# A change to a kernel

A Trainium2 kernel in Tile. Each change is traced through the code before it is run; then its result is given, and at the end why.

## The inputs

From the reference program:

~~~python
D_MODEL = 2048
BATCH = 1
SEQ = 1024
DEPTH = 1
D_MIX = D_MODEL
D_BRANCH = D_MIX // 4
RWKV_HEAD = 64
RWKV_HEADS = D_BRANCH // RWKV_HEAD
RWKV_LORA_W = 64
RWKV_LORA_A = 64
RWKV_GN_EPS = 64e-5
ATT_HEAD = 64
ATT_Q_HEADS = D_BRANCH // ATT_HEAD
ATT_KV_HEADS = 2
ATT_GROUP = ATT_Q_HEADS // ATT_KV_HEADS
WINDOW = 128
ATT_BLOCK = WINDOW
NEG_INF = -1e30
POOL_WINDOWS = (2, 4, 8, 16)
POOL_GROUPS = len(POOL_WINDOWS)
POOL_CH = D_BRANCH // POOL_GROUPS
SGU_CHUNK = 128
SGU_GROUPS = 4
SGU_CH = D_BRANCH // SGU_GROUPS
LN_EPS = 1e-5
NORM_EPS = 1e-6
A_COLS = 3 * D_BRANCH + RWKV_LORA_W + RWKV_LORA_A
B_COLS = D_BRANCH + 2 * ATT_KV_HEADS * ATT_HEAD
C_COLS = D_BRANCH
D_COLS = 2 * D_BRANCH
G_COLS = D_MIX
D_IN = A_COLS + B_COLS + C_COLS + D_COLS + G_COLS
SPLITS = (A_COLS, A_COLS + B_COLS, A_COLS + B_COLS + C_COLS, A_COLS + B_COLS + C_COLS + D_COLS)
kernel_name = 'hybrid_parallel_rwkv7_swa_pool_sgu'
_first_inputs = setup_inputs
~~~

## The kernel

This version passes the check below. Parts that the changes do not touch are left out, as marked.

~~~python
import math
from contextlib import ExitStack
import numpy as np
import concourse.bass as bass
import concourse.tile as tile
from concourse import mybir
F32 = mybir.dt.float32
F32R = mybir.dt.float32r
I32 = mybir.dt.int32
AF = mybir.ActivationFunctionType
ALU = mybir.AluOpType
AX = mybir.AxisListType
PSUM = bass.MemoryType.PSUM
DRAM = bass.MemoryType.DRAM
P = 128
D = 2048
KT = D // P
T = 512
NHALF = 2
MT = 47
# ... lines 21 to 34 stand in the diff
CSTEP = C * C + C
BLOCKS = 2 * NC * CSTEP
VECS = ["shift_mu", "rwkv_w0", "rwkv_a0", "rwkv_k_k", "rwkv_k_a", "rwkv_r_k", "rwkv_ln_w", "rwkv_ln_b",
# ... lines 38 to 44 stand in the diff
        self.n = 0
        self.ahead = {}
        def pool(name, bufs, **kw):
            return es.enter_context(tc.tile_pool(name=name, bufs=bufs, **kw))
        self.cp = pool("const", 1)
        self.gp = pool("gen", 78)
        self.wrp = pool("wraw", 3)
        self.whp = pool("whi", 3)
        self.wlp = pool("wlo", 3)
        self.sm = pool("small", 4)
        self.fp = pool("fsub", 1)
        self.dp = pool("scratch", 2, space=DRAM)
        self.dpc = pool("blocks", 1, space=DRAM)
        self.ps_pj = pool("ps_pj", 2, space=PSUM)
        self.ps_pr = pool("ps_pr", 2, space=PSUM)
        self.ps_ch = pool("ps_ch", 1, space=PSUM)
        self.ps_y = pool("ps_y", 1, space=PSUM)
        self.ps_ot = pool("ps_ot", 2, space=PSUM)
        warm = self.tile(self.sm, [P, 1], "warm")
        self.nc.vector.memset(warm, 0.0)
        self.nc.scalar.activation(out=warm, in_=warm, func=AF.Square)
        self.constants()
    def tile(self, pl, shape, tag, dt=F32):
        self.n += 1
        return pl.tile(list(shape), dt, tag=tag, name=f"{tag}{self.n}")
    def g(self, shape=(P, T), dt=F32):
        return self.tile(self.gp, shape, "g", dt)
    def ps(self, pl, shape=(P, T)):
        return self.tile(pl, shape, pl.name)
    def const(self, name, shape, src=None, queue=None, dt=F32):
        t = self.cp.tile(list(shape), dt, name=name)
        if src is not None:
            (queue or self.nc.gpsimd).dma_start(out=t, in_=src)
        return t
    def constants(self):
        nc, A = self.nc, self.A
        self.sv = self.const("sv", [P, sum(VCOLS)], A["vecs"], nc.scalar)
        off = 0
        v = {}
        for name, n in zip(VECS, VCOLS):
# ... lines 85 to 87 left out
        cb = self.const("shapes", [P, sum(n for _, n in SHAPES)], A["shapes"])
        off = 0
        for name, n in SHAPES:
            setattr(self, name, cb[:, off:off + n])
            off += n
        self.rcnt = self.rcnt.rearrange("p (g t) -> p g t", g=4)
        self.ones = self.const("ones", [P, 1])
        nc.vector.memset(self.ones, 1.0)
        self.cmask = self.const("cmask", [P, T])
        nc.vector.memset(self.cmask, 1.0)
        nc.vector.memset(self.cmask.rearrange("p (c t) -> p c t", t=C)[:, :, 0:1], 0.0)
        self.sink = self.const("sink", [P, 8], A["attn_sinks"].partition_broadcast(P))
        drv = self.const("drv", [P, 13 + 6 * 4])
        self.omm = drv[:, 0:13]
        nc.vector.tensor_scalar(out=self.omm, in0=v["shift_mu"], scalar1=-1.0, scalar2=1.0, op0=ALU.mult, op1=ALU.add)
        dv = [drv[:, 13 + 4 * i:17 + 4 * i] for i in range(6)]
        self.w0h, self.a0h, self.nkk, self.hkk, self.hka, self.omh = dv
        for o, i, m in ((self.w0h, "rwkv_w0", 0.5), (self.a0h, "rwkv_a0", 0.5), (self.nkk, "rwkv_k_k", -1.0),
                        (self.hkk, "rwkv_k_k", 0.5), (self.hka, "rwkv_k_a", 0.5)):
            nc.vector.tensor_scalar(out=o, in0=v[i], scalar1=m, scalar2=None, op0=ALU.mult)
        nc.vector.tensor_scalar(out=self.omh, in0=self.hka, scalar1=-1.0, scalar2=1.0, op0=ALU.mult, op1=ALU.add)
        self.carry = self.const("carry", [P, 13])
        self.state = self.const("state", [P, 4, HD])
# ... lines 111 to 119 stand in the diff
        v_ = self.nc.vector
        v = self.tile(self.sm, [P, n], "nv")
        v_.tensor_scalar(out=v, in0=x, scalar1=scale, scalar2=eps, op0=ALU.mult, op1=ALU.add)
        y = self.tile(self.sm, [P, n], "ny")
        v_.tensor_scalar(out=y.bitcast(I32), in0=v.bitcast(I32), scalar1=1, scalar2=None, op0=ALU.logical_shift_right)
        v_.tensor_scalar(out=y.bitcast(I32), in0=y.bitcast(I32), scalar1=-1, scalar2=0x5F3759DF,
                         op0=ALU.mult, op1=ALU.add)
        for _ in range(3):
            a = self.tile(self.sm, [P, n], "na")
            v_.tensor_tensor(out=a, in0=y, in1=y, op=ALU.mult)
            v_.scalar_tensor_tensor(out=a, in0=a, scalar=-0.5, in1=v, op0=ALU.mult, op1=ALU.mult)
            y2 = self.tile(self.sm, [P, n], "ny")
            v_.scalar_tensor_tensor(out=y2, in0=a, scalar=1.5, in1=y, op0=ALU.add, op1=ALU.mult)
            y = y2
        return y
    def split(self, raw, hi, lo):
        self.nc.scalar.copy(out=hi, in_=raw)
        self.nc.vector.tensor_tensor(out=lo, in0=raw, in1=hi.bitcast(F32), op=ALU.subtract)
    def x_load(self, hf, k):
        x = self.g()
        (self.nc.gpsimd if hf else self.nc.sync).dma_start(out=x, in_=self.A["xT"][hf, :, k * T:(k + 1) * T])
        return x
    def x_square(self, k, x, accs):
        nc = self.nc
        i = k % len(accs)
        if k < len(accs):
            nc.scalar.activation(out=accs[i], in_=x, func=AF.Square)
            return
        sq = self.g()
        nc.scalar.activation(out=sq, in_=x, func=AF.Square)
        (nc.vector if i else nc.gpsimd).tensor_tensor(out=accs[i], in0=accs[i], in1=sq, op=ALU.add)
    def x_rstd(self, hf, accs):
        nc = self.nc
        p = self.ps(self.ps_ot)
        for j in range(4):
            for i, acc in enumerate(accs):
                nc.tensor.matmul(p[:, j:j + 1], acc[:, j * P:(j + 1) * P], self.ones, start=i == 0,
                                 stop=i == len(accs) - 1)
        rs = self.rsqrt(p[:, 0:4], 4, 1.0 / D, RMS_EPS)
        yield
        p = self.ps(self.ps_ot)
        for j in range(4):
            nc.tensor.matmul(p[:, j * P:(j + 1) * P], rs[:, j:j + 1].to_broadcast([P, P]), self.ident, start=True, stop=True)
        self.rstd[hf] = self.g()
        nc.scalar.copy(out=self.rstd[hf], in_=p)
    def first_half(self):
# ... lines 166 to 168 left out
        for k in range(KT):
            if k in (0, 4):
                self.ahead[12, k // 4] = self.w_load(12, k // 4)
            with self.tc.high_priority():
                xs.append(self.x_load(0, k))
        for k in range(KT):
            with self.tc.high_priority():
                hi, lo = self.g(dt=F32R), self.g(dt=F32R)
                w = self.v["pre_norm_w"][:, k:k + 1]
                nc.scalar.activation(out=hi, in_=xs[k], func=AF.Copy, scale=w)
                nc.vector.scalar_tensor_tensor(out=lo, in0=xs[k], scalar=w, in1=hi.bitcast(F32),
                                               op0=ALU.mult, op1=ALU.subtract)
            self.h.append((hi, lo))
# ... lines 182 to 185 left out
        for m, pl in ((12, self.ps_pj), (0, self.ps_pj), (4, self.ps_pr), (8, self.ps_pr)):
            self.ahead[m] = self.proj(m, pl)
            if m == 4:
                for _ in rstd:
                    pass
    def x_stats(self, hf):
        accs, xs = [self.g()], []
        for k in range(KT + 4):
            if k < KT:
                xs.append(self.x_load(hf, k))
            if k >= 4:
                self.x_square(k - 4, xs.pop(0), accs)
            if k % 2:
                yield
        yield from self.x_rstd(hf, accs)
    def second_half(self):
        nc = self.nc
        h, xs = [], []
        for k in range(KT + 2):
            if k < KT:
                xs.append(self.x_load(1, k))
            if k >= 2:
                x, hi, lo = xs.pop(0), self.g(dt=F32R), self.g(dt=F32R)
# ... lines 209 to 211 left out
                h.append((hi, lo))
            yield
        self.h = h
    def w_load(self, m, half):
        with self.tc.high_priority():
            raw = self.tile(self.wrp, [P, 2, T], "wr")
            self.nc.sync.dma_start(out=raw.rearrange("p a b -> p (a b)"),
                                   in_=self.A["w_in"][m, :, half * 1024:(half + 1) * 1024])
        return raw
    def proj(self, m, pl=None):
        nc = self.nc
        p = self.ps(pl or self.ps_pj)
        for half in range(2):
            raw = self.ahead.pop((m, half), None) or self.w_load(m, half)
            for q in range(2):
                with self.tc.high_priority():
                    hi = self.tile(self.whp, [P, 4, P], "wh", F32R)
# ... lines 229 to 237 left out
    def gate(self, j, branch):
        nc = self.nc
        pg = yield 31 + j
        th = self.g()
        nc.scalar.activation(out=th, in_=pg, func=AF.Tanh, scale=0.5)
        nc.vector.scalar_tensor_tensor(out=th, in0=th, scalar=1.0, in1=pg, op0=ALU.add, op1=ALU.mult)
        nc.vector.scalar_tensor_tensor(out=th, in0=th, scalar=0.5, in1=branch, op0=ALU.mult, op1=ALU.mult)
        self.y[j] = th
    def shift(self, pz, m, out):
        nc = self.nc
        mu = self.v["shift_mu"][:, m:m + 1]
        t1 = self.g()
        nc.scalar.activation(out=t1, in_=pz, func=AF.Identity, scale=self.omm[:, m:m + 1])
        nc.vector.scalar_tensor_tensor(out=out[:, 1:T], in0=pz[:, 0:T - 1], scalar=mu, in1=t1[:, 1:T],
                                       op0=ALU.mult, op1=ALU.add)
        nc.vector.scalar_tensor_tensor(out=out[:, 0:1], in0=self.carry[:, m:m + 1], scalar=mu, in1=t1[:, 0:1],
                                       op0=ALU.mult, op1=ALU.add)
        nc.vector.tensor_copy(out=self.carry[:, m:m + 1], in_=pz[:, T - 1:T])
    def lora_in(self):
        nc = self.nc
        lo = self.g()
        self.shift((yield 12), 12, lo)
        self.wup = self.g()
        nc.sync.dma_start(out=self.wup, in_=self.A["wup"])
        self.lt = self.g()
        nc.scalar.activation(out=self.lt[0:64], in_=lo[0:64], func=AF.Tanh)
        nc.vector.tensor_copy(out=self.lt[64:128], in_=lo[64:128])
    def head_rows(self, d, h):
        d = d[h * NC * CSTEP:(h + 1) * NC * CSTEP].rearrange("(c r) -> c r", r=CSTEP)[:, 0:C * C]
        return d.rearrange("c (s t) -> s c t", t=C)
# ... lines 268 to 286 stand in the diff
        nc.scalar.activation(out=tha, in_=pa, func=AF.Tanh, scale=0.5, bias=col(self.a0h))
        nc.vector.tensor_scalar(out=lw, in0=lw, scalar1=-0.5 * DECAY, scalar2=-0.5 * DECAY, op0=ALU.mult, op1=ALU.add)
        cum = self.g()
        nc.vector.tensor_tensor_scan(out=cum, data0=self.cmask, data1=lw, initial=0.0, op0=ALU.mult, op1=ALU.add)
        E = self.g([P, NC, C + 1])
        nc.gpsimd.memset(E[:, :, 0:1], 1.0)
        nc.scalar.activation(out=E[:, :, 1:C + 1], in_=v3(cum), func=AF.Exp)
        e1, e2 = E[:, :, 1:C + 1], E[:, :, 0:C]
        e3 = self.g()
        nc.scalar.activation(out=e3, in_=cum, func=AF.Exp, scale=-1.0)
        f = self.g()
# ... lines 298 to 312 stand in the diff
            bk.append(b)
            qs = slice(q * 256, q * 256 + 256)
            for h in range(2):
                ob, ok = slice(C * h, C * h + C), slice(C * (1 - h), C * (2 - h))
                nc.vector.tensor_tensor(out=b[H[h], :, ob], in0=v3(g1[:, qs])[H[h]], in1=v3(fa[:, qs])[H[h]], op=ALU.mult)
                nc.vector.tensor_tensor(out=b[H[h], :, ok], in0=v3(g1[:, qs])[H[h]], in1=v3(f[:, qs])[H[h]], op=ALU.mult)
        comb = [[self.g([P, 4, 2 * C]) for q in range(2)] for h in range(2)]
        for h in range(2):
            for q in range(2):
                qs, cs = slice(q * 256, q * 256 + 256), slice(q * 4, q * 4 + 4)
                nc.vector.scalar_tensor_tensor(out=comb[h][q][H[h], :, 0:C], in0=v3(k[:, qs])[H[h]],
                                               scalar=self.nkk[H[h], hp:hp + 1], in1=e2[H[h], cs],
                                               op0=ALU.mult, op1=ALU.mult)
# ... lines 326 to 345 stand in the diff
            pq = [self.ps(self.ps_pr, [P, 4, P]) for h in range(2)]
            for c in range(4):
                for h in range(2):
# ... lines 349 to 380 stand in the diff
            return t.rearrange("p c (b i u) -> p c b i u", b=2, i=2)[:, :, :, i]
        def pairs(lhsT, rhs, i):
            p = self.ps(self.ps_pr, [P, NC, 2, 16])
            r = part(rhs, i)
            for c in range(NC):
                for h in range(2):
                    nc.tensor.matmul(p[H[h], c], lhsT[H[h], c], r[H[h], c], start=True, stop=True)
            return p
# ... lines 389 to 394 stand in the diff
            for h in range(2):
                nc.tensor.matmul(p[lo_[h], c], TAT[lo_[h], c, 0:32], Q[lo_[h], c, 0:16], start=True, stop=True)
        pt = pairs(Q, TAT, 1)
        T32, TT = TA, TAT
        for h in range(2):
            nc.vector.tensor_tensor(out=T32[lo_[h], :, 0:16], in0=p[lo_[h]], in1=TA[lo_[h], :, 0:16], op=ALU.add)
        nc.vector.tensor_tensor(out=part(TT, 1), in0=pt, in1=part(TAT, 1), op=ALU.add)
        yield
        Q2 = self.g([P, NC, 32])
        p = self.ps(self.ps_pr, [P, NC, 32])
        for c in range(NC):
            for h in range(2):
# ... lines 407 to 508 stand in the diff
        kd, vt = [self.g(), self.g()], self.g([P, 4, P])
        q = []
        for j in range(4):
            p = yield 13 + j
            t = self.g()
            nc.scalar.activation(out=t, in_=p, func=AF.Copy, scale=HD ** -0.5)
            q.append(t)
        p = yield 17
        for g in range(2):
            nc.scalar.copy(out=kd[g][H[g]], in_=p[H[g]])
            nc.sync.dma_start(out=kd[g][H[1 - g]], in_=kd[g][H[g]])
        p = yield 18
        vs = self.g()
        nc.scalar.copy(out=vs, in_=p)
        p = self.ps(self.ps_ot, [P, 4, P])
        for b in range(4):
            nc.tensor.transpose(p[:, b], vs[:, b * P:(b + 1) * P], self.ident)
        nc.scalar.copy(out=vt, in_=p)
        yb = [self.g() for _ in range(4)]
        sink = self.sink.rearrange("p (g a x) -> p g x a", g=2, x=2)
        def scores(b, g, k0):
            sc = []
            px = [self.ps(self.ps_ot, [P, 2, 2 * WIN]) for x in range(2)]
            for a in range(2):
                if b == 0 and hf:
                    for x in range(2):
                        nc.tensor.matmul(px[x][:, a, 0:WIN], q[2 * g + a][H[x], 0:P], self.kprev[g][H[x]], start=True, stop=True)
                for x in range(2):
                    qb = q[2 * g + a][H[x], b * P:(b + 1) * P]
                    if b:
                        nc.tensor.matmul(px[x][:, a], qb, kd[g][H[x], (b - 1) * P:(b + 1) * P], start=True, stop=True)
                    else:
                        nc.tensor.matmul(px[x][:, a, WIN:], qb, kd[g][H[x], 0:P], start=True, stop=True)
            for x in range(2):
                p = px[x]
                s = self.g([P, 2, 2 * WIN])
                for a in range(2):
                    slope = 2.0 ** -(4 * g + 2 * a + x + 1)
                    nc.vector.scalar_tensor_tensor(out=s[:, a, k0:], in0=self.dist[:, k0:], scalar=-slope,
                                                   in1=p[:, a, k0:], op0=ALU.mult, op1=ALU.add)
                sc.append(s)
            mx = self.tile(self.sm, [P, 2, 2], "mx")
            for x in range(2):
                nc.vector.tensor_reduce(out=mx[:, x], in_=sc[x][:, :, k0:], axis=AX.X, op=ALU.max)
            nm = self.tile(self.sm, [P, 2, 2], "nm")
            nc.vector.tensor_tensor(out=nm, in0=mx, in1=sink[:, g], op=ALU.max)
            es = self.tile(self.sm, [P, 2, 2], "es")
            nc.vector.tensor_tensor(out=es, in0=sink[:, g], in1=nm, op=ALU.subtract)
            nc.vector.tensor_scalar(out=nm, in0=nm, scalar1=-1.0, scalar2=None, op0=ALU.mult)
            nc.scalar.activation(out=es, in_=es, func=AF.Exp)
            den = self.tile(self.sm, [P, 2, 2], "den")
            for x in range(2):
                for a in range(2):
                    nc.scalar.activation(out=sc[x][:, a, k0:], in_=sc[x][:, a, k0:], func=AF.Exp, bias=nm[:, x, a:a + 1],
                                         accum_out=den[:, x, a:a + 1])
            nc.vector.tensor_tensor(out=den, in0=den, in1=es, op=ALU.add)
            nc.vector.reciprocal(out=den, in_=den)
# ... lines 566 to 570 left out
        def weighted(b, g, k0, sc):
            pT = []
            for kb in range(2):
                if k0 and not kb:
                    continue
                p = self.ps(self.ps_ot, [P, 2, 2, P])
                for x in range(2):
                    for a in range(2):
                        nc.tensor.transpose(p[:, x, a], sc[x][:, a, kb * WIN:(kb + 1) * WIN], self.ident)
# ... lines 580 to 641 left out
    def gating_unit(self):
# ... lines 643 to 665 left out
        for c in range(4):
            st = self.tile(self.sm, [P, 6], "bn")
            nc.vector.bn_stats(out=st, in_=vn[c])
            nc.vector.bn_aggr(out=mv[:, c], in_=st)
        rs = self.rsqrt(mv[:, :, 1], 4, 1.0, LN_EPS)
# ... lines 671 to 690 left out
            raw = self.tile(self.wrp, [P, 2, T], "wr")
# ... lines 692 to 702 left out
    def split_y(self):
        hi, lo = self.g(dt=F32R), self.g(dt=F32R)
        self.split(self.y[OUT_ORDER[len(self.y_split)]], hi, lo)
        self.y_split.append((hi, lo))
    def out_evac(self, p, pwb, ssq):
        t, junk = self.g(), self.g()
        self.nc.scalar.activation(out=junk, in_=p, func=AF.Square, accum_out=ssq)
        self.nc.vector.tensor_tensor(out=t, in0=p, in1=pwb, op=ALU.mult)
        return t
    def out_proj(self, hf, back=None):
        nc = self.nc
        last = hf == NHALF - 1
        ssq = self.tile(self.sm, [P, 4, 4], "ssq")
        y = self.y_split
        while len(y) < KT:
            self.split_y()
        o = [[None] * 4 for _ in range(4)]
        for cb in range(4):
            pwb = self.g()
            nc.gpsimd.dma_start(out=pwb, in_=self.A["post_norm_w"][cb * T:(cb + 1) * T].partition_broadcast(P))
            if last and cb == 3:
                break
            p = [self.ps(self.ps_pj if m < 2 else self.ps_pr) for m in range(4)]
            for i in range(KT // 2):
                with self.tc.high_priority():
                    hi = [self.tile(self.whp, [P, T], "wh", F32R) for _ in range(2)]
                    lo = [self.tile(self.wlp, [P, T], "wl", F32R) for _ in range(2)]
# ... lines 730 to 733 left out
                if back is not None:
                    next(back, None)
# ... lines 736 to 740 left out
        if not last:
            for _ in back:
# ... lines 743 to 745 left out
        for i in range(KT // 2):
            hi, lo = [self.g(dt=F32R) for _ in range(2)], [self.g(dt=F32R) for _ in range(2)]
            self.out_weights(3, i, hi, lo)
            w += zip(hi, lo)
        for m in range(4):
            p = self.ps(self.ps_pj)
# ... lines 752 to 754 left out
            rs = self.post_rstd(ssq[:, m:m + 1], 1)
            for cb in (3, 2, 0, 1):
                self.residual(hf, m, cb, o[m][cb], rs[:, 0:1])
    def post_rstd(self, ssq, n):
        s = self.tile(self.sm, [P, n], "ss")
        self.nc.vector.tensor_reduce(out=s, in_=ssq, axis=AX.X, op=ALU.add)
        return self.rsqrt(s, n, 1.0 / D, RMS_EPS)
    def residual(self, hf, m, cb, o, rs):
        nc = self.nc
        rows, cols = slice(hf * T + m * P, hf * T + (m + 1) * P), slice(cb * T, (cb + 1) * T)
        if o is None:
            o = self.g()
            nc.gpsimd.dma_start(out=o, in_=self.dram_o[m, cb])
        x = self.g()
        nc.gpsimd.dma_start(out=x, in_=self.A["x"][rows, cols])
        nc.vector.scalar_tensor_tensor(out=o, in0=o, scalar=rs, in1=x, op0=ALU.mult, op1=ALU.add)
        nc.sync.dma_start(out=self.out[rows, cols], in_=o)
    def finish(self, hf, ssq):
        rs = self.post_rstd(ssq, 4)
        for m in range(4):
# ... lines 775 to 785 stand in the diff
            yield from self.gate(j + i, y[i])
    def mixers(self, hf, back, start):
        self.y, self.y_split, fed = [None] * KT, [], 1
        done = object()
        class Run:
            def __init__(r, gen):
                r.gen, r.want = gen, next(gen, done)
            def proj(r):
                p = self.ahead.pop(r.want, None) or self.proj(r.want)
# ... lines 795 to 798 left out
                r.want = r.gen.send(p)
            def step(r):
                if r.want is None:
                    r.want = next(r.gen, done)
        def feed(r):
            try:
                r.proj()
            except StopIteration:
                r.want = done
        lora = Run(self.lora_in())
        feed(lora)
        rw, nxt, tick = [], 0, 0
        rest, later = [], [lambda: self.gated(4, self.attention(hf)), lambda: self.gated(8, self.pooling(hf)),
# ... lines 812 to 818 stand in the diff
                if isinstance(r.want, int):
                    lead = r
                    break
            if lead is None and later:
                rest.append(Run(later.pop(0)()))
                lead = rest[-1]
            if lead is not None:
                fed += 1
                if fed >= MT:
# ... lines 828 to 834 stand in the diff
                for _ in range(2):
                    r.step()
            for r in rest:
                r.step()
            if tick >= start:
                next(back, None)
        for _ in back:
            pass
    def run(self):
        self.first_half()
        zero = self.g()
# ... lines 846 to 853 stand in the diff
        self.out_proj(1)
def shape_constants():
    s, t = np.arange(64)[:, None], np.arange(64)[None]
    p = np.arange(P)
    f = np.float32
    c = {}
    c["ident"] = np.eye(P)
    c["bones"] = p[:, None] // 64 == p[None] // 64
    c["mki"] = np.tile(np.concatenate([t > s, t >= s], 1), (2, 1))
    c["m32"] = np.tile((s // 32 == t // 32) & (s % 32 < 16) & (t % 32 >= 16), (2, 1))
# ... lines 864 to 872 stand in the diff
    x = a["x"][0]
    r["x"] = np.ascontiguousarray(x)
    r["xT"] = np.ascontiguousarray(x.T.reshape(KT, P, NHALF, T).transpose(2, 1, 0, 3)).reshape(NHALF, P, KT * T)
    r["w_in"] = np.ascontiguousarray(a["w_in"][0].reshape(KT, P, MT, P).transpose(2, 1, 0, 3)).reshape(MT, P, KT * P)
    r["w_out"] = np.ascontiguousarray(a["w_out"][0].reshape(KT, P, 4, T)[OUT_ORDER].transpose(2, 1, 0, 3)).reshape(4, P, KT * T)
    r["vecs"] = np.concatenate([a[n][0].reshape(-1, P).T for n in VECS], 1)
    r["wup"] = np.concatenate([a["rwkv_w_up"][0], a["rwkv_a_up"][0]], 0)
    r["pool_w"] = np.ascontiguousarray(a["pool_w"][0].transpose(1, 0, 2))
    r["sgu_w"] = np.ascontiguousarray(a["sgu_w"][0].transpose(2, 0, 1))
    r["sgu_b"] = np.ascontiguousarray(a["sgu_b"][0])
    r["attn_sinks"] = np.ascontiguousarray(a["attn_sinks"][0])
    r["post_norm_w"] = np.ascontiguousarray(a["post_norm_w"][0])
    return {k: np.ascontiguousarray(v) for k, v in r.items()}
OUT_ORDER = [4 + j for j in range(12)] + [0, 1, 2, 3]
def kernel(**inputs):
    import concourse.bacc as bacc
    from concourse.bass_utils import run_bass_kernel_spmd
    nc = bacc.Bacc("TRN2", target_bir_lowering=False, num_devices=1)
    arrays = lay_out(inputs)
    aps = {k: nc.dram_tensor(f"in_{k}", v.shape, mybir.dt.from_np(v.dtype), kind="ExternalInput").ap()
# ... lines 893 to 899 left out
~~~

## The check

Each version is built for the chip and then run in the instruction-level simulator with its race detector on. The run must end, and the outputs must be finite and agree with the reference within bounds. A version can fail by a data race, a semaphore race, a deadlock, NaN or inf, wrong values, a read of memory that it has not written, or a refusal by the build. The simulator fills memory that was never written with NaN and refuses most reads of bytes that still belong to an earlier tile. Tile gives a tile its slot at its first write; tiles of one tag take their slots in the order in which the code first writes them, while other ready work may be reordered; a deadlock over slots is found when the kernel is built. The race detector takes semaphore waits and drains, with what follows from them, as order. Queue order serves between TensorE's matmuls and transposes, except in the row-tile case below; on another engine it does not order a compute instruction's write after an earlier compute instruction's read, whatever the distance. It also counts as data races, when nothing orders them, two engines on one PSUM bank and 32-partition quadrant, reads included; two matmuls from different row tiles of one tiling mode into one bank and quadrant; and two Pool instructions in which different Q7 cores both read or both write the same 16 partitions, the cores being counted from each operand's start partition. A wait on an engine's compute instruction covers its earlier compute instructions. Most reads of SBUF or PSUM bytes last written under another tensor's name are refused, padding included.

## Change 1, to the kernel above

~~~diff
--- before.py
+++ after.py
@@ -21,14 +21,14 @@
 HD = 64
 C = 64
 NC = T // C
-NHP = 4
+NQD = 2
 WIN = 128
 DECAY = math.exp(-0.5)
 GN_EPS = 64e-5
 LN_EPS = 1e-5
 RMS_EPS = 1e-6
 HALF = (slice(0, 64), slice(64, 128))
-PERIOD = 10
+PERIOD = 18
 DMA_STEPS = 4
 EARLY = 4
 YB = 4
@@ -38,7 +38,7 @@
         "pool_scale", "sgu_norm_w", "pre_norm_w"]
 VCOLS = [13, 4, 4, 4, 4, 4, 4, 4, 4, 4, 16]
 POOL_W = (2, 4, 8, 16)
-SHAPES = [("ident", P), ("bones", P), ("mki", P), ("m32", C), ("dist", 2 * WIN), ("rcnt", 64), ("triu", P)]
+SHAPES = [("ident", P), ("bones", P), ("mki", P), ("m32", C), ("dist", 2 * WIN), ("rcnt", 64), ("triu", P), ("eye2", HD)]
 class Layer:
     def __init__(self, tc, es, A, out):
         self.tc, self.nc, self.A, self.out = tc, tc.nc, A, out
@@ -111,9 +111,9 @@
         self.pcarry = self.const("pcarry", [P, 4, 16])
         for t in (self.carry, self.state, self.pcarry):
             nc.gpsimd.memset(t, 0.0)
-        self.dram_t = [[self.dpc.tile([BLOCKS], F32, name=f"dt{i}{j}") for j in range(2)] for i in range(2)]
+        self.dram_t = [[self.dpc.tile([2 * BLOCKS], F32, name=f"dt{i}{j}") for j in range(2)] for i in range(2)]
         self.dram_o = self.dpc.tile([4, 4, P, T], F32, name="dram_o")
-        self.t16 = self.const("t16", [64, 16, 16], A["eye16"])
+        self.t16 = self.const("t16", [P, 16, 16], A["eye16"])
         self.kprev = [self.const(f"kprev{i}", [P, WIN]) for i in range(2)]
         self.vprev = self.const("vprev", [P, P])
     def rsqrt(self, x, n, scale, eps):
@@ -268,19 +268,25 @@
     def diagonal(self, d):
         d = d.rearrange("(i r) -> i r", r=CSTEP // 4)[:, 0:16 * C]
         return d.rearrange("i (s t) -> i s t", t=C)[:, :, 0:16]
-    def rwkv_prep(self, hp):
+    def rwkv_scores(self, hp):
         nc, H = self.nc, HALF
         col = lambda v: v[:, hp:hp + 1]
         v3 = lambda t: t.rearrange("p (c t) -> p c t", t=C)
         r, k, v = self.g(), self.g(), self.g()
         self.shift((yield hp), hp, r)
         self.shift((yield 4 + hp), 4 + hp, k)
-        self.shift((yield 8 + hp), 8 + hp, v)
-        yield
+        sq = self.g()
+        nc.scalar.activation(out=sq, in_=k, func=AF.Square, scale=col(self.v["rwkv_k_k"]))
+        pn = self.ps(self.ps_pr)
+        nc.tensor.matmul(pn, self.bones, sq, start=True, stop=True)
         pw = self.ps(self.ps_pr)
         nc.tensor.matmul(pw, self.wup[0:64, hp * P:hp * P + P], self.lt[0:64, :], start=True, stop=True)
+        rn = sq
+        nc.vector.tensor_scalar(out=rn, in0=pn, scalar1=1e-24, scalar2=None, op0=ALU.max)
+        nc.vector.reciprocal(out=rn, in_=rn)
         pa = self.ps(self.ps_pr)
         nc.tensor.matmul(pa, self.wup[64:128, hp * P:hp * P + P], self.lt[64:128, :], start=True, stop=True)
+        self.shift((yield 8 + hp), 8 + hp, v)
         lw = self.g()
         nc.scalar.activation(out=lw, in_=pw, func=AF.Tanh, scale=0.5, bias=col(self.w0h))
         tha = self.g()
@@ -298,15 +304,13 @@
         nc.vector.tensor_scalar(out=f, in0=tha, scalar1=col(self.hka), scalar2=col(self.omh), op0=ALU.mult, op1=ALU.add)
         fa = self.g()
         nc.scalar.activation(out=fa, in_=tha, func=AF.Identity, scale=col(self.hkk), bias=col(self.hkk))
-        sq = self.g()
-        nc.scalar.activation(out=sq, in_=k, func=AF.Square, scale=col(self.v["rwkv_k_k"]))
+        nc.gpsimd.tensor_tensor(out=fa, in0=fa, in1=rn, op=ALU.mult)
         kp = self.g()
         nc.vector.tensor_tensor(out=kp, in0=k, in1=f, op=ALU.mult)
         rk = self.g()
         nc.gpsimd.tensor_tensor(out=rk, in0=r, in1=kp, op=ALU.mult)
         g1 = self.g()
         nc.vector.tensor_tensor(out=g1, in0=k, in1=e3, op=ALU.mult)
-        yield
         bk = []
         for q in range(2):
             b = self.g([P, 4, 2 * C])
@@ -326,20 +330,8 @@
                 nc.gpsimd.tensor_tensor(out=comb[h][q][H[h], :, C:2 * C], in0=v3(r[:, qs])[H[h]], in1=e1[H[h], cs],
                                         op=ALU.mult)
         yield
-        pss = self.ps(self.ps_pr)
-        for c in range(NC):
-            for h in range(2):
-                nc.tensor.matmul(pss[H[h], c:c + 1], sq[H[h], c * C:c * C + C], self.bones[H[h], C * h:C * h + 1],
-                                 start=True, stop=True)
-        r2 = self.tile(self.sm, [P, NC], "r2")
-        nc.vector.tensor_scalar(out=r2, in0=pss[:, 0:NC], scalar1=1e-24, scalar2=None, op0=ALU.max)
-        nc.vector.reciprocal(out=r2, in_=r2)
-        mr = self.g([P, NC, C])
-        nc.gpsimd.tensor_tensor(out=mr, in0=self.mki[:, 0:C].unsqueeze(1).to_broadcast([P, NC, C]),
-                                in1=r2.unsqueeze(2).to_broadcast([P, NC, C]), op=ALU.mult)
         L, M = self.g([P, NC, C]), self.g([P, NC, C])
         mk4 = self.mki.unsqueeze(1).to_broadcast([P, 4, P])
-        mki4 = self.mki[:, C:2 * C].unsqueeze(1).to_broadcast([P, 4, C])
         for q in range(2):
             yield
             cs = slice(q * 4, q * 4 + 4)
@@ -349,32 +341,12 @@
                     nc.tensor.matmul(pq[h][:, c], bk[q][H[h], c, :], comb[h][q][H[h], c, :], start=True, stop=True)
             for h in range(2):
                 p, o = pq[h], H[1 - h]
-                nc.vector.tensor_tensor(out=L[H[h], cs], in0=p[H[h], :, 0:C], in1=mr[H[h], cs], op=ALU.mult)
-                nc.vector.tensor_tensor(out=M[H[h], cs], in0=p[H[h], :, C:2 * C], in1=mki4[H[h]], op=ALU.mult)
+                nc.vector.tensor_tensor(out=L[H[h], cs], in0=p[H[h], :, 0:C], in1=mk4[H[h], :, 0:C], op=ALU.mult)
+                nc.vector.tensor_tensor(out=M[H[h], cs], in0=p[H[h], :, C:2 * C], in1=mk4[H[h], :, C:2 * C], op=ALU.mult)
                 nc.vector.tensor_tensor(out=comb[h][q][o], in0=p[o], in1=mk4[o], op=ALU.mult)
-        yield
-        LB = self.tile(self.fp, [64, 16, 16], "LB")
-        dl = self.tile(self.dp, [BLOCKS], "dl")
-        for h in range(2):
-            nc.gpsimd.dma_start(out=self.head_rows(dl, h), in_=L[H[h]])
-        nc.gpsimd.dma_start(out=LB, in_=self.diagonal(dl))
-        for _ in range(DMA_STEPS):
-            yield
-        T16 = self.t16
-        for i in range(1, 16):
-            tmp = self.tile(self.fp, [64, 15, 15], "ftmp")
-            nc.vector.tensor_tensor(out=tmp[:, 0:i, 0:i], in0=T16[:, 0:i, 0:i].rearrange("p j c -> p c j"),
-                                    in1=LB[:, 0:i, i].unsqueeze(1).to_broadcast([64, i, i]), op=ALU.mult)
-            nc.vector.tensor_reduce(out=T16[:, i, 0:i], in_=tmp[:, 0:i, 0:i], axis=AX.X, op=ALU.add)
-        T16t = self.tile(self.fp, [64, 16, 16], "T16t")
-        nc.scalar.copy(out=T16t, in_=T16.rearrange("p t c -> p c t"))
-        TA, TAT = self.g([P, NC, C]), self.g([P, NC, C])
-        for d, src, dst in zip(self.dram_t[hp % 2], (T16, T16t), (TA, TAT)):
-            nc.gpsimd.dma_start(out=self.diagonal(d), in_=src)
-            for h in range(2):
-                nc.gpsimd.dma_start(out=dst[H[h]], in_=self.head_rows(d, h))
-        for _ in range(DMA_STEPS):
-            yield
+        return dict(hp=hp, comb=comb, L=L, M=M, E=E, bk=bk, v=v, rk=rk)
+    def rwkv_merge(self, st, TA, TAT):
+        nc, H, L = self.nc, HALF, st.pop("L")
         L32 = self.g([P, NC, C])
         nc.gpsimd.tensor_tensor(out=L32, in0=L, in1=self.m32.unsqueeze(1).to_broadcast([P, NC, C]), op=ALU.mult)
         def part(t, i):
@@ -389,6 +361,7 @@
         Q = self.g([P, NC, C])
         nc.gpsimd.memset(Q, 0.0)
         nc.scalar.copy(out=part(Q, 0), in_=pairs(L32, TA, 0))
+        yield
         lo_, hi_ = (slice(0, 32), slice(64, 96)), (slice(32, 64), slice(96, 128))
         p = self.ps(self.ps_pr, [P, NC, 16])
         for c in range(NC):
@@ -407,102 +380,166 @@
                 nc.tensor.matmul(p[hi_[h], c], L[lo_[h], c, 32:64], T32[lo_[h], c, 0:32], start=True, stop=True)
         for h in range(2):
             nc.scalar.copy(out=Q2[hi_[h]], in_=p[hi_[h]])
+        yield
         p = self.ps(self.ps_pr, [P, NC, 32])
         for c in range(NC):
             for h in range(2):
                 nc.tensor.matmul(p[lo_[h], c], Q2[hi_[h], c], TT[hi_[h], c, 32:64], start=True, stop=True)
         for h in range(2):
             nc.vector.tensor_copy(out=TT[lo_[h], :, 32:64], in_=p[lo_[h]])
-        yield
-        BK = [self.g([P, NC, HD]) for h in range(2)]
-        SV = [self.g([P, NC, HD]) for h in range(2)]
-        UV = [self.g([P, NC, HD]) for h in range(2)]
-        pb = [self.ps(self.ps_pr, [P, NC, HD]) for h in range(2)]
-        for c in range(NC):
+        st["TT"] = TT
+    def rwkv_prep(self, qd):
+        nc, H = self.nc, HALF
+        sts = []
+        for i in range(2):
+            sts.append((yield from self.rwkv_scores(2 * qd + i)))
+        yield
+        LB = self.tile(self.fp, [P, 16, 16], "LB")
+        dl = self.tile(self.dp, [2 * BLOCKS], "dl")
+        for i, st in enumerate(sts):
             for h in range(2):
-                nc.tensor.transpose(pb[h][:, c], bk[c // 4][H[h], c % 4, :], self.ident[H[h], H[h]])
-        for h in range(2):
-            nc.scalar.copy(out=BK[h], in_=pb[h])
-        p = self.ps(self.ps_pr, [P, NC, HD])
-        for c in range(NC):
+                nc.gpsimd.dma_start(out=self.head_rows(dl, 2 * i + h), in_=st["L"][H[h]])
+        nc.gpsimd.dma_start(out=LB, in_=self.diagonal(dl))
+        yield
+        EC = self.tile(self.sm, [P, NC, 2], "EC")
+        SV = [[self.g([P, 4, 2, HD]) for q in range(2)] for h in range(2)]
+        UV = [[self.g([P, 4, 2, HD]) for q in range(2)] for h in range(2)]
+        for i, st in enumerate(sts):
+            nc.gpsimd.tensor_copy(out=EC[:, :, i], in_=st["E"][:, :, C])
+            dg = self.g([P, NC, HD])
+            nc.gpsimd.tensor_tensor(out=dg, in0=self.eye2.unsqueeze(1).to_broadcast([P, NC, HD]),
+                                    in1=st["E"][:, :, C:C + 1].to_broadcast([P, NC, HD]), op=ALU.mult)
+            BK = [self.g([P, NC, HD]) for h in range(2)]
+            pb = [self.ps(self.ps_pr, [P, NC, HD]) for h in range(2)]
+            bk = st.pop("bk")
+            for c in range(NC):
+                for h in range(2):
+                    nc.tensor.matmul(pb[h][:, c], bk[c // 4][H[h], c % 4, :], dg[H[h], c], start=True, stop=True)
             for h in range(2):
-                nc.tensor.matmul(p[H[1 - h], c], v[H[h], c * C:c * C + C], self.ident[H[h], H[h]], start=True, stop=True)
-        for h in range(2):
-            nc.scalar.copy(out=SV[h][H[1 - h]], in_=p[H[1 - h]])
-            nc.scalar.copy(out=UV[h][H[1 - h]], in_=p[H[1 - h]])
-        p = self.ps(self.ps_pr)
-        rkb = self.tile(self.sm, [P, P], "rkb")
-        nc.gpsimd.tensor_scalar(out=rkb, in0=self.bones, scalar1=col(self.v["rwkv_r_k"]), scalar2=None, op0=ALU.mult)
-        nc.tensor.matmul(p, rkb, rk, start=True, stop=True)
-        bv = self.g()
-        nc.vector.tensor_tensor(out=bv, in0=p, in1=v, op=ALU.mult)
-        return dict(hp=hp, comb=comb, TT=TT, M=M, BK=BK, SV=SV, UV=UV, r2=r2, E=E, bv=bv)
+                nc.scalar.copy(out=BK[h], in_=pb[h])
+            st["BK"] = BK
+            yield
+        for q in range(2):
+            p = self.ps(self.ps_pr, [P, 4, 2, HD])
+            for c in range(4):
+                for i, st in enumerate(sts):
+                    for h in range(2):
+                        nc.tensor.matmul(p[H[1 - h], c, i], st["v"][H[h], (4 * q + c) * C:(4 * q + c + 1) * C],
+                                         self.ident[H[h], H[h]], start=True, stop=True)
+            for h in range(2):
+                nc.scalar.copy(out=SV[h][q][H[1 - h]], in_=p[H[1 - h]])
+                nc.scalar.copy(out=UV[h][q][H[1 - h]], in_=p[H[1 - h]])
+            yield
+        for i, st in enumerate(sts):
+            p = self.ps(self.ps_pr)
+            rkb = self.tile(self.sm, [P, P], "rkb")
+            nc.gpsimd.tensor_scalar(out=rkb, in0=self.bones, scalar1=self.v["rwkv_r_k"][:, st["hp"]:st["hp"] + 1],
+                                    scalar2=None, op0=ALU.mult)
+            nc.tensor.matmul(p, rkb, st.pop("rk"), start=True, stop=True)
+            bv = self.g()
+            nc.vector.tensor_tensor(out=bv, in0=p, in1=st.pop("v"), op=ALU.mult)
+            st["bv"] = bv
+        yield
+        T16 = self.t16
+        for i in range(1, 16):
+            tmp = self.tile(self.fp, [P, 15, 15], "ftmp")
+            nc.vector.tensor_tensor(out=tmp[:, 0:i, 0:i], in0=T16[:, 0:i, 0:i].rearrange("p j c -> p c j"),
+                                    in1=LB[:, 0:i, i].unsqueeze(1).to_broadcast([P, i, i]), op=ALU.mult)
+            nc.vector.tensor_reduce(out=T16[:, i, 0:i], in_=tmp[:, 0:i, 0:i], axis=AX.X, op=ALU.add)
+        T16t = self.tile(self.fp, [P, 16, 16], "T16t")
+        nc.scalar.copy(out=T16t, in_=T16.rearrange("p t c -> p c t"))
+        TA = [self.g([P, NC, C]) for i in range(2)]
+        TAT = [self.g([P, NC, C]) for i in range(2)]
+        for d, src, dst in zip(self.dram_t[qd], (T16, T16t), (TA, TAT)):
+            nc.gpsimd.dma_start(out=self.diagonal(d), in_=src)
+            for i in range(2):
+                for h in range(2):
+                    nc.gpsimd.dma_start(out=dst[i][H[h]], in_=self.head_rows(d, 2 * i + h))
+        for _ in range(DMA_STEPS):
+            yield
+        runs = [self.rwkv_merge(st, TA[i], TAT[i]) for i, st in enumerate(sts)]
+        done = object()
+        while all([next(r, done) is not done for r in runs]):
+            yield
+        return dict(qd=qd, sts=sts, SV=SV, UV=UV, EC=EC)
     def rwkv_chain(self, st):
         nc, H = self.nc, HALF
-        hp, comb, TT, M, BK, SV, UV, r2, E = [st[x] for x in ("hp", "comb", "TT", "M", "BK", "SV", "UV", "r2", "E")]
+        qd, sts, SV, UV, EC = [st[x] for x in ("qd", "sts", "SV", "UV", "EC")]
+        comb, TT, M, BK = [[s[x] for s in sts] for x in ("comb", "TT", "M", "BK")]
+        pr = slice(2 * qd, 2 * qd + 2)
         for h in range(2):
-            nc.vector.tensor_copy(out=SV[h][H[h], 0], in_=self.state[H[h], hp])
-        yp = self.ps(self.ps_y, [P, NC, HD])
-        def outputs(cs):
-            for c in cs:
-                for h in range(2):
-                    nc.tensor.matmul(yp[H[h], c], comb[h][c // 4][:, c % 4, C:2 * C], SV[h][:, c], start=c == 0,
-                                     stop=False, skip_group_check=True)
-            for c in cs:
-                for h in range(2):
-                    nc.tensor.matmul(yp[H[h], c], M[H[h], c], UV[h][H[h], c], start=False, stop=c == NC - 1,
-                                     skip_group_check=True)
+            nc.vector.tensor_copy(out=SV[h][0][H[h], 0], in_=self.state[H[h], pr])
+        yn = []
+        def outputs(q):
+            yp = self.ps(self.ps_y, [P, 4, 2, HD])
+            for c in range(4):
+                for i in range(2):
+                    for h in range(2):
+                        nc.tensor.matmul(yp[H[h], c, i], comb[i][h][q][:, c, C:2 * C], SV[h][q][:, c, i],
+                                         start=c == 0 and i == 0, stop=False, skip_group_check=True)
+            for c in range(4):
+                for i in range(2):
+                    for h in range(2):
+                        nc.tensor.matmul(yp[H[h], c, i], M[i][H[h], 4 * q + c], UV[h][q][H[h], c, i], start=False,
+                                         stop=c == 3 and i == 1, skip_group_check=True)
+            return yp.rearrange("p c i d -> p (c i) d")
+        def normed(yp):
+            sm = self.tile(self.sm, [P, 8], "gm")
+            nc.vector.tensor_reduce(out=sm, in_=yp, axis=AX.X, op=ALU.add)
+            nc.vector.tensor_scalar(out=sm, in0=sm, scalar1=1.0 / HD, scalar2=None, op0=ALU.mult)
+            d = self.g([P, 8, HD])
+            nc.vector.tensor_tensor(out=d, in0=yp, in1=sm.unsqueeze(2).to_broadcast([P, 8, HD]), op=ALU.subtract)
+            s2 = self.g([P, 8, HD])
+            nc.scalar.activation(out=s2, in_=d, func=AF.Square)
+            vs = self.tile(self.sm, [P, 8], "gv")
+            nc.vector.tensor_reduce(out=vs, in_=s2, axis=AX.X, op=ALU.add)
+            rs = self.rsqrt(vs, 8, 1.0 / HD, GN_EPS)
+            nc.gpsimd.tensor_tensor(out=d, in0=d, in1=rs.unsqueeze(2).to_broadcast([P, 8, HD]), op=ALU.mult)
+            yn.append(d)
         for c in range(NC):
             yield
             q, cc = c // 4, c % 4
-            pt = self.ps(self.ps_ch, [P, 3, HD])
+            pt = self.ps(self.ps_ch, [P, 3, 2, HD])
+            for i in range(2):
+                for h in range(2):
+                    nc.tensor.matmul(pt[H[h], 0, i], comb[i][h][q][:, cc, 0:C], SV[h][q][:, cc, i], start=True, stop=True)
+            SD = self.tile(self.sm, [P, 2, HD], "SD")
             for h in range(2):
-                nc.tensor.matmul(pt[H[h], 0], comb[h][q][:, cc, 0:C], SV[h][:, c], start=True, stop=True)
-            SD = self.tile(self.sm, [P, HD], "SD")
-            for h in range(2):
-                nc.gpsimd.tensor_scalar(out=SD[H[h]], in0=SV[h][H[h], c], scalar1=E[H[h], c, C:C + 1], scalar2=None,
-                                        op0=ALU.mult)
-            X = self.tile(self.sm, [P, HD], "X")
+                nc.gpsimd.tensor_tensor(out=SD[H[h]], in0=SV[h][q][H[h], cc],
+                                        in1=EC[H[h], c].unsqueeze(2).to_broadcast([HD, 2, HD]), op=ALU.mult)
+            X = self.tile(self.sm, [P, 2, HD], "X")
             nc.vector.tensor_copy(out=X, in_=pt[:, 0])
-            for h in range(2):
-                nc.tensor.matmul(pt[H[h], 1], TT[H[h], c], X[H[h]], start=True, stop=True)
-            nc.scalar.activation(out=UV[0][H[0], c], in_=pt[H[0], 1], func=AF.Copy, scale=r2[H[0], c:c + 1])
-            nc.vector.tensor_scalar(out=UV[1][H[1], c], in0=pt[H[1], 1], scalar1=r2[H[1], c:c + 1], scalar2=None,
-                                    op0=ALU.mult)
-            for h in range(2):
-                nc.tensor.matmul(pt[H[h], 2], BK[h][:, c], UV[h][:, c], start=True, stop=True)
+            for i in range(2):
+                for h in range(2):
+                    nc.tensor.matmul(pt[H[h], 1, i], TT[i][H[h], c], X[H[h], i], start=True, stop=True)
+            nc.scalar.copy(out=UV[0][q][H[0], cc], in_=pt[H[0], 1])
+            nc.vector.tensor_copy(out=UV[1][q][H[1], cc], in_=pt[H[1], 1])
+            for i in range(2):
+                for h in range(2):
+                    nc.tensor.matmul(pt[H[h], 2, i], BK[i][h][:, c], UV[h][q][:, cc, i], start=True, stop=True)
             if c < NC - 1:
+                q1, c1 = (c + 1) // 4, (c + 1) % 4
                 for h in range(2):
-                    nc.vector.scalar_tensor_tensor(out=SV[h][H[h], c + 1], in0=pt[H[h], 2], scalar=E[H[h], c, C:C + 1],
-                                                   in1=SD[H[h]], op0=ALU.mult, op1=ALU.add)
+                    nc.vector.tensor_tensor(out=SV[h][q1][H[h], c1], in0=pt[H[h], 2], in1=SD[H[h]], op=ALU.add)
             else:
-                nc.vector.scalar_tensor_tensor(out=self.state[:, hp], in0=pt[:, 2], scalar=E[:, c, C:C + 1], in1=SD,
-                                               op0=ALU.mult, op1=ALU.add)
-            if c % YB == YB - 1:
-                outputs(range(c + 1 - YB, c + 1))
-        yield
-        sm = self.tile(self.sm, [P, NC], "gm")
-        nc.vector.tensor_reduce(out=sm, in_=yp, axis=AX.X, op=ALU.add)
-        nc.vector.tensor_scalar(out=sm, in0=sm, scalar1=1.0 / HD, scalar2=None, op0=ALU.mult)
-        d = self.g([P, NC, HD])
-        nc.vector.tensor_tensor(out=d, in0=yp, in1=sm.unsqueeze(2).to_broadcast([P, NC, HD]), op=ALU.subtract)
-        s2 = self.g([P, NC, HD])
-        nc.scalar.activation(out=s2, in_=d, func=AF.Square)
-        vs = self.tile(self.sm, [P, NC], "gv")
-        nc.vector.tensor_reduce(out=vs, in_=s2, axis=AX.X, op=ALU.add)
-        rs = self.rsqrt(vs, NC, 1.0 / HD, GN_EPS)
-        yn = self.g([P, NC, HD])
-        nc.gpsimd.tensor_tensor(out=yn, in0=d, in1=rs.unsqueeze(2).to_broadcast([P, NC, HD]), op=ALU.mult)
-        yield
-        yield
-        ya = self.g()
-        p = self.ps(self.ps_pr)
-        for c in range(NC):
-            for h in range(2):
-                nc.tensor.matmul(p[H[h], c * C:c * C + C], yn[H[h], c], self.ident[H[h], H[h]], start=True, stop=True)
-        nc.scalar.activation(out=ya, in_=p, func=AF.Identity, scale=self.v["rwkv_ln_w"][:, hp:hp + 1],
-                             bias=self.v["rwkv_ln_b"][:, hp:hp + 1])
-        nc.gpsimd.tensor_tensor(out=ya, in0=ya, in1=st["bv"], op=ALU.add)
+                nc.vector.tensor_tensor(out=self.state[:, pr], in0=pt[:, 2], in1=SD, op=ALU.add)
+            if cc == 3:
+                normed(outputs(q))
+        yield
+        yield
+        ya = []
+        for i, s in enumerate(sts):
+            hp = s["hp"]
+            y = self.g()
+            p = self.ps(self.ps_pr)
+            for c in range(NC):
+                for h in range(2):
+                    nc.tensor.matmul(p[H[h], c * C:c * C + C], yn[c // 4][H[h], 2 * (c % 4) + i], self.ident[H[h], H[h]],
+                                     start=True, stop=True)
+            nc.scalar.activation(out=y, in_=p, func=AF.Identity, scale=self.v["rwkv_ln_w"][:, hp:hp + 1],
+                                 bias=self.v["rwkv_ln_b"][:, hp:hp + 1])
+            nc.gpsimd.tensor_tensor(out=y, in0=y, in1=s["bv"], op=ALU.add)
+            ya.append(y)
         return ya
     def attention(self, hf):
         nc, H = self.nc, HALF
@@ -775,11 +812,12 @@
             for cb in range(4):
                 yield
                 self.residual(hf, m, cb, None, rs[:, m:m + 1])
-    def rwkv(self, hp):
-        st = yield from self.rwkv_prep(hp)
+    def rwkv(self, qd):
+        st = yield from self.rwkv_prep(qd)
         ya = yield from self.rwkv_chain(st)
         yield
-        yield from self.gate(hp, ya)
+        for i in range(2):
+            yield from self.gate(2 * qd + i, ya[i])
     def gated(self, j, branch):
         y = yield from branch
         for i in range(4):
@@ -812,7 +850,7 @@
                            lambda: self.gated(12, self.gating_unit())]
         while True:
             lead = None
-            if nxt < NHP and tick >= nxt * PERIOD:
+            if nxt < NQD and tick >= nxt * PERIOD:
                 rw.append(Run(self.rwkv(nxt)))
                 nxt += 1
             for r in rw + rest:
@@ -828,7 +866,7 @@
                     for _ in range(EARLY):
                         self.split_y()
                 feed(lead)
-            elif nxt == NHP and all(r.want is done for r in rw + rest):
+            elif nxt == NQD and all(r.want is done for r in rw + rest):
                 break
             tick += 1
             for r in rw:
@@ -846,8 +884,8 @@
         self.nc.gpsimd.memset(zero, 0.0)
         for d in self.dram_t:
             for t in d:
-                for h in range(2):
-                    self.nc.gpsimd.dma_start(out=self.head_rows(t, h), in_=zero[HALF[h]].rearrange("p (c t) -> p c t", c=NC))
+                for h in range(4):
+                    self.nc.gpsimd.dma_start(out=self.head_rows(t, h), in_=zero[HALF[h % 2]].rearrange("p (c t) -> p c t", c=NC))
         self.mixers(0, self.x_stats(1), 30)
         ssq = self.out_proj(0, self.second_half())
         self.mixers(1, self.finish(0, ssq), 4)
@@ -864,9 +902,10 @@
     dist = p[:, None] + WIN - np.arange(2 * WIN)[None]
     c["dist"] = np.where((dist >= 0) & (dist < WIN), dist, 1e33)
     c["rcnt"] = np.tile(np.concatenate([1.0 / np.minimum(np.arange(16) + 1, w) for w in POOL_W])[None], (P, 1))
+    c["eye2"] = np.tile(np.eye(HD), (2, 1))
     c["triu"] = p[None] >= p[:, None]
     return {"shapes": np.concatenate([c[n].astype(f) for n, _ in SHAPES], 1),
-            "eye16": np.tile(np.eye(16, dtype=f)[None], (64, 1, 1))}
+            "eye16": np.tile(np.eye(16, dtype=f)[None], (P, 1, 1))}
 def lay_out(inputs):
     a = {k: np.asarray(v) for k, v in inputs.items()}
     r = shape_constants()
~~~

### Trace

1. Hunks in order.
 - Header: `NHP` becomes `NQD = 2`; `PERIOD` 10 → 18; `eye2` adds 64 columns to `shapes`.
 - `dram_t` doubles; `t16` goes to 128 partitions.
 - `rwkv_scores`: `pn`, `pw`, `pa` (pool `ps_pr`) are written before `yield 8 + hp`; `rn` is multiplied into `fa`; the `pss`/`r2`/`mr` block goes.
 - `rwkv_merge`: the 16→64 merge, with two added yields.
 - `rwkv_prep(qd)`: two score passes, one `LB`/`T16` solve for four heads, `EC`, `SV`, `UV`, `BK`, `bv`.
 - `rwkv_chain`: `pt` is `[P, 3, 2, HD]`, `yp` is `[P, 4, 2, HD]` taken twice, `SD`/`X` double, then two `ya`.
 - `rwkv`, `mixers`, `run` and the constants follow.

2. PSUM size. `pt` is 3·2·64·4 = 1536 B and `yp` is 4·2·64·4 = 2048 B; each fits a 2 KiB bank. The pools hold 2+2+1+1+2 = 8 banks, unchanged.

3. SBUF space.
 - `gen`: 78·2080 = 162240 (`E` is the largest tile in the printed lines). `wraw`, `whi`, `wlo`: 12288+6144+6144. Sum 186816.
 - Constants at 32 B padding: 288+3840+32+2048+32+160+64+1024+256+1024+1024+512 = 10304.
 - `small`, visible tags: twelve of 32 B, `EC` 64, `ssq` 64, `rkb`, `SD`, `X` 512 each: 2048·4 = 8192.
 - `fsub`: 1024+928+1024 = 2976.
 
 The total of the printed tiles is 208288 against about 208 KiB, which the Trainium skill's SBUF page gives as what is left after the DMA scratch. That leaves about 4,500 B for tiles in left-out lines, such as `mv`. Growth is 256+2048+128 = 2432 B. The left-out tiles cannot be summed, so a small risk stays open.

4. Solve over four heads. `dl` has 2·BLOCKS = 4·NC·CSTEP elements and `head_rows(dl, 2*i+h)` uses h = 0..3, so it ends exactly at the end. `diagonal` splits by CSTEP//4 = 1040 into 4·8·4 = 128 rows, matching `LB` `[P, 16, 16]`. `run` zeroes `head_rows(t, h)` for h in 0..3, so blocks off the diagonal read as zero. `T16` entries on and above the diagonal come from `eye16`, now P rows.

5. Normalisation. Before, `r2` scaled the masked L rows and the chain's `U`. Now `rn` is broadcast over each head's channels by `bones` and goes into `fa`, the factor of the `ob` half of `b`. That half supplies the rows for L, M and `BK`, so 1/‖k‖² enters each use once. `rn = sq` is overwritten only after the `pn` matmul read it; Tile tracks that dependency.

6. State decay. `BK` is now a matmul with `dg = eye2·E[:, :, C]`, so the last decay scales BK's columns, and `SD` carries `EC`. The removed `scalar=E[...]` is thereby replaced. `eye2` stacks two 64-identities, so both halves have one. `st["E"][:, :, C]` is `[P, NC]`, like `EC[:, :, i]`. GpSimd operands here are all SBUF.

7. Does the new place of `yield 8 + hp` keep PSUM slots across a switch? The lines are `nc.tensor.matmul(pw, ...)`, `nc.tensor.matmul(pa, ...)`, `self.shift((yield 8 + hp), 8 + hp, v)`, and only then `lw = self.g()` with the tanh of `pw`, and the tanh of `pa`. `ps_pr` has two buffers. `pn` takes one, `pw` the other, and `pa` takes `pn`'s after the `ALU.max` read. During the yield both slots are held, with their readers later in the code. Whether this bites depends on what another run emits in the gap.

8. Who can run in the gap? `feed(lead)` ends at the yield; then, in the same trip, `for r in rw` steps every other run twice. Counting run 0, whose rw steps are two per tick:
 - Ticks 0, 1, 2 feed 0, 4, 8. End of tick 2: two steps, into the q loop.
 - End of tick 3: q=1 done, want 1. Ticks 4, 5, 6 feed 1, 5, 9. End of tick 6: two steps.
 - End of tick 7: second scores return and the yield after it, then the `LB` load. Tick 8: two `BK`. Tick 9: two `SV`. Tick 10: `bv`, then the solve to the first DMA yield. Tick 11: second and third DMA yields.
 - Tick 12: fourth DMA yield, then merge to its first yield. The merge has three yields. Tick 13: second and third.
 - Tick 14: merge ends and the chain reaches its c=0 yield, then c=1. Tick 15: c=2, 3. Tick 16: c=4, 5. Tick 17: c=6, 7.
 
 The lead is looked for in `rw` before `rest`, so attention or pooling does not shift this count.

9. Tick 18: `tick >= nxt * PERIOD` holds with nxt=1, so run 1 is made, wants 2, and is fed; it then wants 6. Run 0 does c=7 and stops at the first of the two closing yields, then at the second. Tick 19: run 1 is fed 6 and writes `pn`, `pw`, `pa`, stopping at `yield 8 + hp` (10). Run 0's next step emits the `ya` block: `p = self.ps(self.ps_pr)`, transposing matmuls, then `nc.scalar.activation(out=y, in_=p, ...)` with `y = self.g()`. It lands exactly in the gap. Run 1 is fed 10 at tick 20.

10. Can the scheduler reorder out of it? Run 0's `p` needs a `ps_pr` slot, so it waits for the release of `pw` or `pa`, and each release waits for its tanh read. Those tanhs first-write `lw` and `tha`, tiles of tag `g`. Run 0's `y`, also of tag `g`, is first written earlier in the code, and tiles of one tag are first written in code order. So `lw` waits for `y`, `y` waits for `p`, `p` waits for `pw`'s slot, and `pw` waits for `lw`. The cycle is closed. Free `gen` slots do not help, because the order within the tag stands. In the old `rwkv_prep` no yield stood between those matmuls and their tanhs.

11. Remaining places.
 - Two merges per round: each holds at most two `ps_pr` tiles (`p` and `pt`) and reads them before its next yield, so no slot is carried over.
 - `ps_y`: `normed` reads `yp` before the next yield. `ps_ch`: `pt` is read within its trip.
 - `UV[h][q][H[1 - h]]` is written in prep and `H[h]` in the chain before the `BK` matmul reads all rows of that chunk.
 - `outputs` starts each half only at c=0, i=0, so one bits-clear per quadrant of the bank; later columns find clear bits and overwrite, as the PSUM page describes for disjoint columns.

12. Weighing: the arithmetic and indices hold. The slot cycle of steps 7 to 10 follows from fixed tick counts in `mixers(0, ...)` and does not depend on timing, so it outranks the open space sum. The forecast is a deadlock over `ps_pr` slots and `g` order, found when the kernel is built. The remaining doubt is the left-out tiles in step 3 and the left-out lines inside `Run.proj`.

Verdict before the run: it deadlocks (chance of passing: 7 in 100).

### Result

The version deadlocked.

~~~text
DeadlockException: Deadlock detected!
Tile rkb2366_11867 (needed by I-11868, InstTensorScalarPtr from kernel.py::436) is waiting for a slot of tag 'rkb' of pool 'small' (bufs=4); all of that tag's slots are held by rkb1795_8948, rkb1798_8954, rkb891_4419, rkb894_4425.
Tile ps_pr610_3030 (needed by I-3031, InstMatmult from kernel.py::537) is waiting for a slot of tag 'ps_pr' of pool 'ps_pr' (bufs=2); all of that tag's slots are held by ps_pr607_3023, ps_pr608_3027.
Tile ps_ot634_3176 (needed by I-3177, InstMatmult from kernel.py::616) is waiting for a slot of tag 'ps_ot' of pool 'ps_ot' (bufs=2); all of that tag's slots are held by ps_ot613_3069, ps_ot614_3070.
Tile ps_pj660_3304 (needed by I-3311, InstMatmult from kernel.py::234) is waiting for a slot of tag 'ps_pj' of pool 'ps_pj' (bufs=2); all of that tag's slots are held by ps_pj621_3101, ps_pj639_3197.
Tile wr725_3591 (needed by I-3592, InstDMACopy from kernel.py::218) is waiting for a slot of tag 'wr' of pool 'wraw' (bufs=3); all of that tag's slots are held by wr666_3339, wr699_3465, wr704_3499.
Tile wh669_3357 (needed by I-3359, InstTensorCopy from kernel.py::136) is waiting for a slot of tag 'wh' of pool 'whi' (bufs=3); all of that tag's slots are held by wh662_3307, wh664_3323, wh667_3341.
If the tiles on a line above must be live at the same time, raise bufs= for their tag or give some of them another tag.
  line 934, in kernel: with tile.TileContext(nc) as tc:
~~~

## Trying a fix

Steps 7 to 10 found this. `ps_pr610_3030`, wanted at `kernel.py::537`, is the first `p` of the `ya` block; `ps_pr607_3023` and `ps_pr608_3027` are `pw` and `pa`, held across `yield 8 + hp`. Numbering puts `y` at 609, before `lw`. The yield must precede them.

~~~diff
--- before.py
+++ after.py
@@ -276,4 +276,5 @@
         self.shift((yield hp), hp, r)
         self.shift((yield 4 + hp), 4 + hp, k)
+        self.shift((yield 8 + hp), 8 + hp, v)
         sq = self.g()
         nc.scalar.activation(out=sq, in_=k, func=AF.Square, scale=col(self.v["rwkv_k_k"]))
@@ -287,5 +288,4 @@
         pa = self.ps(self.ps_pr)
         nc.tensor.matmul(pa, self.wup[64:128, hp * P:hp * P + P], self.lt[64:128, :], start=True, stop=True)
-        self.shift((yield 8 + hp), 8 + hp, v)
         lw = self.g()
         nc.scalar.activation(out=lw, in_=pw, func=AF.Tanh, scale=0.5, bias=col(self.w0h))
~~~

With the third projection taken before `pn`, all three `ps_pr` tiles are written and read in one uninterrupted stretch, so `ya` can no longer come between `pw` and its tanh. The values and tick count stay as they were. The main remaining risk is hidden behind the first fault: 78 `gen` slots are tight when the second quad merges beside 32 tiles of `h` and the finished branches. A wrong value or a Pool race later on is also possible. Chance of passing: 57 in 100.

The patched version deadlocked.

~~~text
DeadlockException: Deadlock detected!
Tile g916_4491 (needed by I-4492, InstDMACopy from kernel.py::140) is waiting for a slot of tag 'g' of pool 'gen' (bufs=78); all of that tag's slots are held by g109_516, g20_169, g21_170, g22_173, g23_174, g24_177, g25_178, g26_181, g27_182, g28_185, g29_186, g30_189, g31_190, g32_193, g33_194, g34_197, g35_198, g363_1684, g36_201, g37_202, g38_205, g39_206, g40_209, g41_210, g42_213, g43_214, g44_217, g45_218, g46_221, g47_222, g489_2407, g48_225, g490_2408, g49_226, g503_2483, g50_229, g51_230, g527_2606, g540_2679, g629_3162, g647_3258, g685_3413, g686_3414, g687_3415, g688_3416, g689_3425 [cut]
Tile ps_pj957_4707 (needed by I-4714, InstMatmult from kernel.py::234) is waiting for a slot of tag 'ps_pj' of pool 'ps_pj' (bufs=2); all of that tag's slots are held by ps_pj918_4495, ps_pj934_4578.
[cut]
~~~

### A second try, on top of the first

The first fault is gone: no `ps_pr` line shows. It hid one over `gen`, where `g916_4491`, an `x_load` DMA at line 140, finds 78 slots held; the list is cut. From `rkb894`, `bv`, fifteen `ftmp`, `T16t` and `TA`/`TAT` reach 915, so 916 is the first `x_stats` load. The second quad then keeps 8 `comb`, 2 `L`, 2 `M`, 4 `BK`, 8 `SV`/`UV`, 2 `bv` and 4 `TA`/`TAT`, 30 tiles, beside 32 of `h`. The change doubled that set. Delaying the loads alone would leave the merges, adding about three, no room. So `SV`/`UV` should be filled after the merges, with two `v` tiles kept instead, the loads begun after the chain, and two slots paid for by `rkb`, `SD` and `X`.

~~~diff
--- before.py
+++ after.py
@@ -48,5 +48,6 @@
             return es.enter_context(tc.tile_pool(name=name, bufs=bufs, **kw))
         self.cp = pool("const", 1)
-        self.gp = pool("gen", 78)
+        self.gp = pool("gen", 80)
+        self.sp = pool("step", 2)
         self.wrp = pool("wraw", 3)
         self.whp = pool("whi", 3)
@@ -420,23 +421,12 @@
             st["BK"] = BK
             yield
-        for q in range(2):
-            p = self.ps(self.ps_pr, [P, 4, 2, HD])
-            for c in range(4):
-                for i, st in enumerate(sts):
-                    for h in range(2):
-                        nc.tensor.matmul(p[H[1 - h], c, i], st["v"][H[h], (4 * q + c) * C:(4 * q + c + 1) * C],
-                                         self.ident[H[h], H[h]], start=True, stop=True)
-            for h in range(2):
-                nc.scalar.copy(out=SV[h][q][H[1 - h]], in_=p[H[1 - h]])
-                nc.scalar.copy(out=UV[h][q][H[1 - h]], in_=p[H[1 - h]])
-            yield
         for i, st in enumerate(sts):
             p = self.ps(self.ps_pr)
-            rkb = self.tile(self.sm, [P, P], "rkb")
+            rkb = self.tile(self.sp, [P, P], "rkb")
             nc.gpsimd.tensor_scalar(out=rkb, in0=self.bones, scalar1=self.v["rwkv_r_k"][:, st["hp"]:st["hp"] + 1],
                                     scalar2=None, op0=ALU.mult)
             nc.tensor.matmul(p, rkb, st.pop("rk"), start=True, stop=True)
             bv = self.g()
-            nc.vector.tensor_tensor(out=bv, in0=p, in1=st.pop("v"), op=ALU.mult)
+            nc.vector.tensor_tensor(out=bv, in0=p, in1=st["v"], op=ALU.mult)
             st["bv"] = bv
         yield
@@ -461,4 +451,15 @@
         done = object()
         while all([next(r, done) is not done for r in runs]):
+            yield
+        for q in range(2):
+            p = self.ps(self.ps_pr, [P, 4, 2, HD])
+            for c in range(4):
+                for i, st in enumerate(sts):
+                    for h in range(2):
+                        nc.tensor.matmul(p[H[1 - h], c, i], st["v"][H[h], (4 * q + c) * C:(4 * q + c + 1) * C],
+                                         self.ident[H[h], H[h]], start=True, stop=True)
+            for h in range(2):
+                nc.scalar.copy(out=SV[h][q][H[1 - h]], in_=p[H[1 - h]])
+                nc.scalar.copy(out=UV[h][q][H[1 - h]], in_=p[H[1 - h]])
             yield
         return dict(qd=qd, sts=sts, SV=SV, UV=UV, EC=EC)
@@ -504,9 +505,9 @@
                 for h in range(2):
                     nc.tensor.matmul(pt[H[h], 0, i], comb[i][h][q][:, cc, 0:C], SV[h][q][:, cc, i], start=True, stop=True)
-            SD = self.tile(self.sm, [P, 2, HD], "SD")
+            SD = self.tile(self.sp, [P, 2, HD], "SD")
             for h in range(2):
                 nc.gpsimd.tensor_tensor(out=SD[H[h]], in0=SV[h][q][H[h], cc],
                                         in1=EC[H[h], c].unsqueeze(2).to_broadcast([HD, 2, HD]), op=ALU.mult)
-            X = self.tile(self.sm, [P, 2, HD], "X")
+            X = self.tile(self.sp, [P, 2, HD], "X")
             nc.vector.tensor_copy(out=X, in_=pt[:, 0])
             for i in range(2):
@@ -887,5 +888,5 @@
                 for h in range(4):
                     self.nc.gpsimd.dma_start(out=self.head_rows(t, h), in_=zero[HALF[h % 2]].rearrange("p (c t) -> p c t", c=NC))
-        self.mixers(0, self.x_stats(1), 30)
+        self.mixers(0, self.x_stats(1), 40)
         ssq = self.out_proj(0, self.second_half())
         self.mixers(1, self.finish(0, ssq), 4)
~~~

At the merges the second quad should need about 27 tiles instead of 33, and the `x_stats` loads come once its chain is emitted. At `E`'s 2080 B a slot, two more `gen` slots cost 4160 B; two buffers instead of four for `rkb`, `SD` and `X` return 3072 B, so the trace's space total rises by 1088 B to 209376 of about 212,800. The left-out gating unit may still raise the count while the chain holds 26 tiles, and values have not yet been checked. Chance of passing: 52 in 100.

The patched version passed the check.

The run confirms that both deadlocks are gone and the values hold in the simulator; the patched version was not run on a chip. It cures the faults and gives up the overlap of `x_stats` with the second chain. The later `SV`/`UV` fill, the later start and the two slots were not tested apart. "The change doubled that set" is false: before the change a pair's `BK`, `SV` and `UV` were made after its merge, so they added nothing to its set while it ran. "916 is the first `x_stats` load" is false too: `accs` takes a number just before the first load, and 915 is the last `TAT`, so 916 is the third load. The holder list is cut and the gating unit is left out, so what fills the rest of the 78 slots is not shown.

## Why change 1 failed

Two rules of Tile decide. First writes of one tag come in code order, so a late reader that first writes a `g` tile can wait behind another run's `g` tile. And a tag of SBUF or PSUM tiles may not need more live tiles than it has slots. Before the change, no yield stood between `pw` or `pa` and its tanh, and `BK`, `SV` and `UV` were made only after the merge, one pair at a time. The second rule bit once the first fault was gone.

On a chip. The build stops while the instructions are being ordered, so no program exists and nothing reaches a chip.

The trace in hindsight. Steps 7 to 10 decided the first deadlock. The message shows the holders and the waiter on the `ps_pr` side; the `g` order in step 10 rests on Tile's rule.

Step 9 is false in "Run 1 is fed 10 at tick 20". At the end of tick 19 run 0 already wants 31 and stands first in `rw`; ticks 20 and 21 feed 31 and 32, so run 1 gets 10 at tick 22. The gap is longer and the cycle unchanged. The same delay puts run 1's solve at tick 30. `tick += 1` stands before `if tick >= start`, so `x_stats` has emitted its first two loads at the end of tick 29, and the third follows the solve.

What the trace missed is the second deadlock. Step 3 summed the bytes of `gen` but nowhere were its live tiles counted, and step 10's "Free `gen` slots do not help" speaks only of the cycle. The space that step 3 left open sufficed even with two more slots. The doubt about `Run.proj` did not matter.

To carry over. When a yield is moved between a tile's first write and its last reader in interleaved Tile generators, check whether another run can need a slot of that tile's tag in the gap, and whether the late reader first writes a tile of a tag that run also uses. When work is batched, also count the live tiles of each tag at the peak, not only the bytes of its pool.
